# A change to a kernel

A Trainium2 kernel in raw Bass. Each change is traced through the code before it is run; then its result is given, and at the end why.

## The inputs

From the reference program:

~~~python
D_MODEL = 1024
BATCH = 1
SEQ = 2048
DEPTH = 1
DEC_BATCH = 1
DEC_SEQ = 32
PAST_LEN = 1024
CHUNK = 64
D_MIX = D_MODEL
ML_HEADS = 4
ML_DIM = 128
ML_WIDTH = ML_HEADS * ML_DIM
SB_HEADS = 8
SB_DIM = 64
SB_WIDTH = SB_HEADS * SB_DIM
Q_BLOCK = 128
D_FF = 2816
CONV_W = 3
EPS = 1e-6
SPLIT_SIZES = (ML_WIDTH, ML_WIDTH, ML_WIDTH, ML_WIDTH, ML_HEADS, ML_HEADS, SB_WIDTH, SB_WIDTH, SB_WIDTH)
D_IN = 4 * ML_WIDTH + 2 * ML_HEADS + 3 * SB_WIDTH
kernel_name = "hymba_mlstm_stickbreaking_convffn_step"
_drawn_inputs = setup_inputs
def setup_inputs(seed: int = 0) -> dict:
    key = jax.random.key(seed)
    ks = jax.random.split(key, 32)
    nrm = lambda k, shape: jax.random.normal(k, shape, jnp.float32)
    return {
        "x_prompt": nrm(ks[0], (BATCH, SEQ, D_MODEL)),
        "x_sample": nrm(ks[1], (DEC_BATCH, DEC_SEQ, D_MODEL)),
        "c_prompt": nrm(ks[2], (BATCH, D_MODEL)),
        "c_sample": nrm(ks[3], (DEC_BATCH, D_MODEL)),
        "state_mlstm_c": 0.1 * nrm(ks[4], (DEPTH, DEC_BATCH, ML_HEADS, ML_DIM, ML_DIM)),
        "state_mlstm_n": 0.5 * nrm(ks[5], (DEPTH, DEC_BATCH, ML_HEADS, ML_DIM)),
        "state_mlstm_m": 0.5 * nrm(ks[6], (DEPTH, DEC_BATCH, ML_HEADS)),
        "cache_sb_k": nrm(ks[7], (DEPTH, DEC_BATCH, PAST_LEN, SB_HEADS, SB_DIM)),
        "cache_sb_v": nrm(ks[8], (DEPTH, DEC_BATCH, PAST_LEN, SB_HEADS, SB_DIM)),
        "state_ffn_conv": nrm(ks[9], (DEPTH, DEC_BATCH, CONV_W - 1, 2 * D_FF)),
        "w_ada": 0.5 * D_MODEL ** -0.5 * nrm(ks[10], (DEPTH, D_MODEL, 6 * D_MODEL)),
        "b_ada": 0.01 * nrm(ks[11], (DEPTH, 6 * D_MODEL)),
        "norm1_w": 1.0 + 0.02 * nrm(ks[12], (DEPTH, D_MODEL)),
        "w_in": D_MODEL ** -0.5 * nrm(ks[13], (DEPTH, D_MODEL, D_IN)),
        "b_ig": 0.1 * nrm(ks[14], (DEPTH, ML_HEADS)),
        "b_fg": 3.0 + 0.5 * nrm(ks[15], (DEPTH, ML_HEADS)),
        "ml_norm_w": 1.0 + 0.02 * nrm(ks[16], (DEPTH, ML_HEADS, ML_DIM)),
        "sb_q_norm_w": 1.0 + 0.02 * nrm(ks[17], (DEPTH, SB_DIM)),
        "sb_k_norm_w": 1.0 + 0.02 * nrm(ks[18], (DEPTH, SB_DIM)),
        "sb_out_norm_w": 1.0 + 0.02 * nrm(ks[19], (DEPTH, SB_WIDTH)),
        "w_out": D_MIX ** -0.5 * nrm(ks[20], (DEPTH, D_MIX, D_MODEL)),
        "norm2_w": 1.0 + 0.02 * nrm(ks[21], (DEPTH, D_MODEL)),
        "w_up": D_MODEL ** -0.5 * nrm(ks[22], (DEPTH, D_MODEL, 2 * D_FF)),
        "w_conv": CONV_W ** -0.5 * nrm(ks[23], (DEPTH, CONV_W, 2 * D_FF)),
        "b_conv": 0.01 * nrm(ks[24], (DEPTH, 2 * D_FF)),
        "w_down": D_FF ** -0.5 * nrm(ks[25], (DEPTH, D_FF, D_MODEL)),
    }
def setup_inputs(seed=0):
    import zlib
    import numpy as np
    out = dict(_drawn_inputs(seed))
    spreads = {}
    factors = {'cache_sb_k': 4.362,
     'b_fg': 2.693,
     'ml_norm_w': 8.0,
     'sb_q_norm_w': 8.0,
     'sb_k_norm_w': 2.823,
     'sb_out_norm_w': 8.0,
     'norm2_w': 2.784,
     'b_conv': 8.0}
    for name, (base, spread) in spreads.items():
        noise = np.random.default_rng([zlib.crc32(name.encode()), seed]).standard_normal(out[name].shape)
        drawn = base * np.exp(spread * noise) if base else spread * noise
        out[name] = __import__('jax').numpy.asarray(drawn.astype(out[name].dtype))
    for name, factor in factors.items():
        out[name] = (out[name] * factor).astype(out[name].dtype)
    return out
~~~

## The kernel

This version passes the check below. Parts that the changes do not touch are left out, as marked.

~~~python
from contextlib import ExitStack
import numpy as np
import concourse.bass as bass
from concourse import mybir
F32 = mybir.dt.float32
F32R = mybir.dt.float32r
ACT = mybir.ActivationFunctionType
ALU = mybir.AluOpType
AX = mybir.AxisListType
P = 128
D = 1024
KD = D // P
SEQ, DEC, PAST = 2048, 32, 1024
NPT = SEQ // P
NT = NPT + 1
TOK = NT * P
MH, MD = 4, 128
SH, SD = 8, 64
W5 = 512
# ... lines 20 to 24 left out
NMOD = 2 * KD
# ... lines 26 to 32 left out
def at_least(eng, sem, value):
    if not (isinstance(value, int) and value <= 0):
        eng.wait_ge(sem, value)
def tok(t):
    return bass.ds(t * P, P)
class Kernel:
    def __init__(self, nc, ctx, dram):
        self.nc, self.ctx, self.d = nc, ctx, dram
        self.nsem, self.own = 0, []
    def sem(self, name):
        self.nsem += 1
        self.own.append(self.nc.alloc_semaphore(f"{name}_{self.nsem}"))
        return self.own[-1]
    def end_phase(self):
        self.nc.clear_and_free_semaphores(self.own)
        self.own = []
        self.nc.all_engine_barrier()
    def sems(self, *names):
        return [self.sem(n) for n in names]
# ... lines 52 to 54 left out
def sbuf(nc, ctx, name, shape, dt=F32):
    return ctx.enter_context(nc.sbuf_tensor(name, shape, dt))
def psum(nc, ctx, name, shape):
    return ctx.enter_context(nc.psum_tensor(name, shape, F32))
def modulation(k, c):
    nc, d = k.nc, k.d
    loaded, bias_in, zero, sig_ready, silu_ready, mod_psum, rows_ready, mod_turned, mod_ready, scale1, lead = k.sems(
        "c_loaded", "bias_loaded", "zeroed", "sigmoid_ready", "silu_ready", "mod_summed", "mod_rows_ready", "mod_turned",
        "mod_ready", "scale_ready", "scale_plus_one")
    NCH = NMOD // 4
# ... lines 65 to 70 left out
        rows = sbuf(nc, s, "mod_rows", [2, NCH, W5])
        bias = sbuf(nc, s, "b_ada_rows", [2, NCH * W5])
# ... lines 73 to 110 left out
            nc.gpsimd.tensor_copy(c["tri_r"][:], c["tri"][:]).then_inc(zero, 1)
            nc.gpsimd.tensor_copy(c["far_r"][:], c["far"][:]).then_inc(zero, 1)
            nc.gpsimd.tensor_copy(c["ident_r"][:], c["ident"][:]).then_inc(zero, 1)
# ... lines 114 to 146 left out
                mm = nc.tensor.transpose(pt[:, j], rows[:, j // 4, j % 4 * P:(j % 4 + 1) * P], c["ident"][0:2, 0:2])
# ... lines 148 to 163 left out
def normalise(k, c, src, scale, shift0, hH, hL, name="a"):
    nc, d = k.nc, k.d
    NX = 4
    x_in = [k.sem(f"x_loaded{n}") for n in range(NX)]
# ... lines 168 to 180 left out
            def load(i):
                at_least(sp, x_turned, i.t - NX + 1)
                sp.dma_start(x[:, i.j], src[tok(i.t), :]).then_inc(x_in[i.j], 16)
# ... lines 184 to 239 left out
            def turn(i):
                pe.wait_ge(x_scaled, i.t + 1)
                at_least(pe, act_part, i.t - 1)
                for kk in range(KD):
                    mm = nc.tensor.transpose(pT[:, i.u, kk * P:(kk + 1) * P], x[:, i.j, kk * P:(kk + 1) * P],
                                             c["ident"][:])
                mm.then_inc(x_turned, 1)
            turns_of_four(pe, turn)
def project(k, c, hH, hL, w_dram, group0, n_groups, out_dram, normed):
    nc, d = k.nc, k.d
    NB, NS, NR, NW = 5 if normed else 6, 4, 4, 11 if normed else 12
    raw_in = [k.sem(f"w_raw_loaded{n}") for n in range(NR)]
    w_high, w_low, w_used, summed, taken = k.sems("w_high", "w_low", "w_used", "projected", "psum_taken")
    stored = [k.sem(f"proj_stored{n}") for n in range(NS)]
    if normed:
        squared, reduced, std_ready, rstd_ready, scaled, weighted, norm_in, q_scaled, turned, turn_taken = k.sems(
            "squared", "reduced", "std_ready", "rstd_ready", "scaled", "weighted", "norm_w_loaded", "q_weight_scaled",
            "qk_turned", "turn_taken")
# ... lines 258 to 260 left out
    with ExitStack() as s:
# ... lines 262 to 280 left out
        def _(sp):
            def load(g, kk, first=False):
                if not (first and kk < NR):
                    sp.wait_ge(w_low, g * KD + kk - NR + 1)
                sp.dma_start(raw[:, kk % NR],
                             w_dram[bass.ds(group0 + g, 1), kk * P:(kk + 1) * P, :].rearrange("o p n -> (o p) n")
                             ).then_inc(raw_in[kk % NR], 16)
            def group(g, last):
                for t in range(NT):
# ... lines 290 to 292 left out
                    dst = out_dram[bass.ds(group0 + g, 1), t * P:(t + 1) * P, :].rearrange("o p n -> (o p) n")
# ... lines 294 to 303 left out
        def _(act):
            def split(g, kk, free=False):
                act.wait_ge(raw_in[kk % NR], 16 * (g * (KD // NR) + kk // NR + 1))
                if not free and kk < AHEAD:
                    act.wait_ge(summed, (g - 1) * NT)
                elif not free:
                    act.wait_ge(w_used, (g - 1) * (KD - AHEAD) + kk - AHEAD + 1)
                nc.scalar.activation(wH[:, slot(act, g, kk), :], raw[:, kk % NR].unsqueeze(1),
                                     ACT.Copy).then_inc(w_high, 1)
# ... lines 313 to 320 left out
            def std(g, t):
                act.wait_ge(reduced, g * NT + t + 1)
                nc.scalar.activation(nst[:, t % 2, 1], nst[:, t % 2, 0], ACT.Sqrt, bias=c["eps"][:],
                                     scale=1.0 / SD).then_inc(std_ready, 1)
# ... lines 325 to 351 left out
        def _(pool):
            if normed:
                pool.dma_start(nw[:], d["sb_norms"]).then_inc(norm_in, 16)
            def store_turned(n):
                g, t = n // NT, n % NT
                pool.wait_ge(turn_taken, n + 1)
                dst = d["qk_T"][g, :, :, t * P:(t + 1) * P].rearrange("(j a) e t -> (a e) j t", a=2)
# ... lines 359 to 384 left out
        if normed:
            @block.vector
            def _(dve):
# ... lines 388 to 390 left out
                with dve.Fori(0, n_groups) as g:
                    for t in range(NT):
# ... lines 393 to 406 left out
                        nc.vector.tensor_tensor(heads, heads, nw[:, bass.ds(g, 1), :].to_broadcast([P, SH, SD]),
                                                ALU.mult).then_inc(weighted, 1)
        @block.tensor
        def _(pe):
# ... lines 411 to 430 left out
            def turn(n):
                pe.wait_ge(weighted, n + 1)
                at_least(pe, turn_taken, n)
                for j in range(4):
                    mm = nc.tensor.transpose(pT[:, j], stage[:, n % NT % NS, j * P:(j + 1) * P], c["ident"][:])
                mm.then_inc(turned, 1)
            group(0, True)
            if normed:
                group(1, False)
                turn(2 * NT - 2)
                turn(2 * NT - 1)
            elif n_groups > 1:
                with pe.Fori(1, n_groups) as g:
                    group(g, False)
def project_gates(k, c, hH, hL):
    nc, d = k.nc, k.d
    raw_in, high, low, summed, taken, stored = k.sems("wg_loaded", "wg_high", "wg_low", "gates_summed", "gates_taken",
                                                      "gates_stored")
    spans = [(n * W5, W5) for n in range(SEQ // W5)] + [(SEQ, P)]
    with ExitStack() as s:
        raw = sbuf(nc, s, "graw", [P, KD, 8])
        wH = sbuf(nc, s, "gwH", [P, KD, 8], F32R)
        wL = sbuf(nc, s, "gwL", [P, KD, 8], F32R)
        out = sbuf(nc, s, "gout", [8, TOK])
        acc = psum(nc, s, "gacc", [8, 5, W5])
        block = s.enter_context(nc.Block())
        @block.sync
        def _(sp):
            sp.dma_start(raw[:], d["w_gate"].rearrange("(k p) n -> p k n", p=P)).then_inc(raw_in, 16)
            sp.wait_ge(taken, len(spans))
            sp.dma_start(d["gates_d"], out[:]).then_inc(stored, 16)
            sp.wait_ge(stored, 16)
        @block.vector
        def _(dve):
            dve.wait_ge(raw_in, 16)
            nc.vector.tensor_copy(wH[:], raw[:]).then_inc(high, 1)
            dve.wait_ge(high, 1)
            nc.vector.tensor_tensor(wL[:], raw[:], wH[:].bitcast(F32), ALU.subtract).then_inc(low, 1)
            for n, (a, w) in enumerate(spans):
                dve.wait_ge(summed, n + 1)
                nc.vector.tensor_copy(out[:, a:a + w], acc[:, n, 0:w]).then_inc(taken, 1)
        @block.tensor
        def _(pe):
            pe.wait_ge(low, 1)
            for n, (a, w) in enumerate(spans):
                for kk in range(KD):
                    for m, (wt, h) in enumerate(((wH, hH), (wH, hL), (wL, hH))):
# ... lines 478 to 748 stand in the diff
    qk_high, qk_low, qk_turned, qk_taken, v_in, v_high, v_low, w_in = k.sems(
        "qk_high", "qk_low", "qk_turned", "qk_taken", "v_loaded", "v_high", "v_low", "w_out_loaded")
    (q_in, k_in, z_ready, z_bound, e_ready, l_ready, sp_raw, sp_ready, high, low, later_ready, z_full, a_ready, ah_ready,
     al_ready, av_done, zeroed, o_taken, folded, fold_taken, stored) = k.sems(
        "q_loaded", "k_loaded", "z_ready", "z_bounded", "exp_ready", "ln_ready", "softplus_raw", "softplus_ready",
        "softplus_high", "softplus_low", "later_sum_ready", "exponent_ready", "a_ready", "a_high", "a_low", "av_done",
        "zeroed", "o_taken", "o_folded", "fold_taken", "o_stored")
    with ExitStack() as s:
        q = sbuf(nc, s, "bq", [P, 2, SH, P], F32R)
        K = sbuf(nc, s, "bK", [P, N, SH, P], F32R)
        V = sbuf(nc, s, "bV", [P, N, SH, 2, SD], F32R)
        xq = sbuf(nc, s, "bxq", [P, SH, SD])
        xk = sbuf(nc, s, "bxk", [P, N, W5])
        xv = sbuf(nc, s, "bxv", [P, N, W5])
        parts = sbuf(nc, s, "bparts", [P, 2, SH, 3, SD], F32R)
        ring = {n: sbuf(nc, s, f"b{n}", [P, 2, W], dt) for n, dt in (
            ("E", F32), ("L", F32), ("SP", F32), ("SH", F32R), ("SL", F32R), ("A", F32), ("AH", F32R), ("AL", F32R),
            ("CA", F32))}
        Osb = sbuf(nc, s, "bO", [P, W])
        out = sbuf(nc, s, "bout", [P, W5])
        Z = psum(nc, s, "b_z", [P, NZ, W5])
        O = psum(nc, s, "b_out", [P, W5])
        F = psum(nc, s, "b_fold", [DEC, W5])
        pT = psum(nc, s, "b_turn", [P, 2, 4, P])
        block = s.enter_context(nc.Block())
        heads = lambda ap: ap.rearrange("p (h t) -> p h t", t=DEC)
        over_heads = lambda ap: ap[:, 0:DEC].unsqueeze(1).to_broadcast([P, SH, DEC])
        col = lambda h: slice(h * DEC, (h + 1) * DEC)
        @block.sync
        def _(sp):
            own = tok(NPT)
            sp.dma_start(xq[:].rearrange("p h e -> p (h e)"), d["proj_out"][5, own, :]).then_inc(q_in, 16)
            for x, g, cache, sem in ((xk, 6, "past_k", k_in), (xv, 3, "past_v", v_in)):
                sp.dma_start(x[:, 0], d["proj_out"][g, own, :]).then_inc(sem, 16)
                sp.dma_start(x[:, 1:], d[cache].rearrange("(b p) n -> p b n", p=P)).then_inc(sem, 16)
            sp.dma_start(w_out[:], d["w_out"].rearrange("(k p) n -> p k n", p=P)).then_inc(w_in, 16)
            sp.wait_ge(w_in, 16)
            sp.wait_ge(fold_taken, 1)
            sp.dma_start(d["o_d"][SEQ:, :], out[:]).then_inc(stored, 16)
            sp.wait_ge(stored, 16)
# ... lines 789 to 791 left out
        turns += [(n, half, 0, K[:, n, 4 * half:4 * half + 4]) for n in range(N) for half in range(2)]
        turns_of = lambda i: range(0, 4) if i == 0 else range(2 * i + 2, 2 * i + 4)
        @block.scalar
        def _(act):
            def parts_high(i):
# ... lines 797 to 802 left out
                src = xq[:] if i == 0 else xk[:, i - 1].rearrange("p (h e) -> p h e", e=SD)
# ... lines 804 to 807 left out
            for i in range(N + 1):
                if i < N:
                    parts_high(i + 1)
                for n in turns_of(i):
                    act.wait_ge(qk_turned, n + 1)
                    nc.scalar.activation(turns[n][3], pT[:, n % 2], ACT.Copy).then_inc(qk_taken, 1)
            act.preload_act_table_set("natural_log_exp_and_others")
            for m in range(N + 1):
                if m < N:
                    act.wait_ge(z_bound, m + 1)
                    at = ring["E"][:, m % 2]
                    nc.scalar.activation(at, at, ACT.Exp).then_inc(e_ready, 1)
                    act.wait_ge(e_ready, m + 1)
# ... lines 821 to 832 left out
        def _(dve):
            v = nc.vector
            def bound(m):
                dve.wait_ge(z_ready, m + 1)
                if m >= 2:
                    dve.wait_ge(l_ready, m - 1)
                v.tensor_scalar(ring["E"][:, m % 2], Z[:, m % NZ, 0:W], 41.0, None, ALU.min).then_inc(z_bound, 1)
            for i in range(N + 1):
                src = xq[:] if i == 0 else xk[:, i - 1].rearrange("p (h e) -> p h e", e=SD)
# ... lines 842 to 857 left out
                v.tensor_tensor(at, ring["L"][:, m % 2], Z[:, m % NZ, 0:W], ALU.max).then_inc(sp_raw, 1)
                if m == 0:
                    dve.wait_ge(sp_raw, 1)
                    v.tensor_tensor(heads(at), heads(at), over_heads(c["keep"]), ALU.mult).then_inc(sp_ready, 1)
# ... lines 862 to 864 left out
                v.tensor_tensor(ring["SL"][:, m % 2], at, ring["SH"][:, m % 2].bitcast(F32), ALU.subtract).then_inc(low, 1)
# ... lines 866 to 869 left out
                v.tensor_tensor(ring["AL"][:, m % 2], ring["A"][:, m % 2], ring["AH"][:, m % 2].bitcast(F32),
                                ALU.subtract).then_inc(al_ready, 1)
# ... lines 872 to 889 left out
                g.tensor_copy(ring["SH"][:, m % 2], ring["SP"][:, m % 2]).then_inc(high, 1)
# ... lines 891 to 893 left out
                g.tensor_tensor(ring["CA"][:, (m + 1) % 2], ring["CA"][:, m % 2], ring["SP"][:, m % 2],
                                ALU.add).then_inc(later_ready, 1)
        @block.tensor
        def _(pe):
            mm = nc.tensor.matmul
            go = dict(start=False, stop=True, skip_group_check=True)
            def z(m):
                if m >= NZ:
                    pe.wait_ge(ah_ready, m - NZ + 1)
                for h in range(SH):
                    for part in range(2):
                        op = mm(Z[:, m % NZ, col(h)], K[:, blk(m), h], q[:, part, h, 0:DEC],
                                start=(h == 0 and part == 0), stop=(part == 1), skip_group_check=True)
                op.then_inc(z_ready, 1)
            def av(m):
                for n, (src, sem) in enumerate((("AH", ah_ready), ("AL", al_ready))):
                    pe.wait_ge(sem, m + 1)
                    for h in range(SH):
                        op = mm(O[:, col(h)], V[:, blk(m), h].rearrange("p n e -> p (n e)"), ring[src][:, m % 2, col(h)],
                                start=(m == 0 and n == 0 and h == 0), stop=(m == N - 1 and n == 1),
                                skip_group_check=True)
                op.then_inc(av_done, 1)
# ... lines 916 to 946 left out
            for h in range(SH):
                op = mm(F[:, h * SD:(h + 1) * SD], Osb[:, col(h)], c["fold"][:], start=(h == 0), stop=True,
                        skip_group_check=True)
            op.then_inc(folded, 1)
def gate_rows(k, c, gc, dec):
    nc, d = k.nc, k.d
    (loaded, mask_ready, biased, abs_ready, e_ready, l_ready, lf_ready, padded, b_ready, m_ready, mp_ready, u_ready, args_ready,
     w_ready, stored, zeroed, turned, taken, dec_args, dec_sum) = k.sems(
# ... lines 955 to 957 left out
    with ExitStack() as s:
        def row(name):
            return sbuf(nc, s, name, [MH, NT, P])
        IG, FG, AB, LF, B, M, U, G, cm = map(row, ("rIG", "rFG", "rAB", "rLF", "rB", "rM", "rU", "rG", "rcm"))
# ... lines 962 to 965 left out
        W = sbuf(nc, s, "rW", [96, NT, P])
# ... lines 967 to 1053 left out
                mm = nc.tensor.transpose(pw[:, n // 5, (n % 5) * 96:(n % 5 + 1) * 96], W[:, n], c["ident"][0:96, 0:96])
            mm.then_inc(turned, 1)
            pe.wait_ge(dec_args, 1)
            nc.tensor.matmul(pd[:, 0:NT * MH], c["nones"][0:MH, :], dd[:].rearrange("h n g -> h (n g)"),
                             start=True, stop=True).then_inc(dec_sum, 1)
def mlstm(k, c, gc, dec):
    nc, d = k.nc, k.d
    MA = MD + 1
    qkv_in = [k.sem("qkv_loaded0"), k.sem("qkv_loaded1")]
    ug_in = [k.sem("ug_loaded0"), k.sem("ug_loaded1")]
    stored = [k.sem("h_stored0"), k.sem("h_stored1")]
# ... lines 1065 to 1074 left out
    NM = 6 * KD - NMOD
# ... lines 1076 to 1078 left out
        bias = sbuf(nc, s, "mbias", [2, NM * P])
# ... lines 1080 to 1087 left out
        T = sbuf(nc, s, "mT", [P, 2, 3, MH, P])
# ... lines 1089 to 1091 left out
        C = [sbuf(nc, s, "mC0", [P, MH, MA]), sbuf(nc, s, "mC1", [P, MH, MA])]
# ... lines 1093 to 1148 left out
            def body(t, u, r, first):
                pool.wait_ge(h_ready, t + 1)
                pool.dma_start(d["h_d"][tok(t), :], H[:, u].rearrange("p h e -> p (h e)")).then_inc(stored[u], 16)
# ... lines 1152 to 1322 left out
    x_in = [k.sem(f"tile_loaded{n}") for n in range(4)]
    res_in = [k.sem("residual_loaded0"), k.sem("residual_loaded1")]
    stored = [k.sem("x1_stored0"), k.sem("x1_stored1")]
# ... lines 1326 to 1357 left out
            def load(i):
                at_least(sp, turned, i.t - 3)
                sp.dma_start(y[:, i.j, 0:W5], d["h_d"][tok(i.t), :]).then_inc(x_in[i.j], 16)
                sp.dma_start(y[:, i.j, W5:], d["o_d"][tok(i.t), :]).then_inc(x_in[i.j], 16)
                sp.dma_start(o[:, i.j], d["proj_out"][4, tok(i.t), :]).then_inc(x_in[i.j], 16)
# ... lines 1363 to 1376 left out
            def store(i):
                pool.wait_ge(x1_ready, i.t + 1)
                pool.dma_start(d["x1_d"][tok(i.t), :], mix[:, i.u]).then_inc(stored[i.u], 16)
# ... lines 1380 to 1455 left out
            def turn(i):
                pe.wait_ge(y_ready, 2 * i.t + 2)
                at_least(pe, y_low, i.t - 1)
                for kk in range(KD):
                    mm = nc.tensor.transpose(pT[:, i.u, kk * P:(kk + 1) * P], y[:, i.j, kk * P:(kk + 1) * P],
                                             c["ident"][:])
                mm.then_inc(turned, 1)
# ... lines 1463 to 1479 left out
def ffn_up(k, c, hH, hL):
    nc, d = k.nc, k.d
    NV = 5
    WT = (SEQ + DEC) // NV
# ... lines 1484 to 1488 left out
     turned, ends_taken, ends_stored, history_set, stored) = k.sems(
# ... lines 1490 to 1497 left out
        V = sbuf(nc, s, "fV", [P, 2, SEQ + DEC])
# ... lines 1499 to 1513 left out
            def load(i, first):
                for j in range(2):
                    if not first:
                        sp.wait_ge(w_low, 2 * i + j - 1)
                    sp.dma_start(raw[:, j], d["w_up"].rearrange("(q p) n -> p q n", p=P)
                                 [:, :, bass.ds(j * FF + i * P, P)]).then_inc(raw_in[j], 16)
            def store(i):
                sp.wait_ge(act_ready, i + 1)
                sp.dma_start(d["act_d"][0:NPT, :, bass.ds(i, 1), :].rearrange("t p o e -> p t (o e)"),
                             V[:, 0, 0:SEQ].rearrange("p (t e) -> p t e", e=P)).then_inc(stored, 16)
                sp.dma_start(d["act_d"][NPT, :, bass.ds(i, 1), 0:DEC].rearrange("p o e -> p (o e)"),
                             V[:, 0, SEQ:]).then_inc(stored, 16)
# ... lines 1526 to 1537 left out
            def split(i, j, free=False):
                act.wait_ge(raw_in[j], 16 * i + 16)
                if not free:
                    act.wait_ge(up_done, NV * (2 * i + j - 1))
                nc.scalar.activation(wH[:, j], raw[:, j], ACT.Copy).then_inc(w_high, 1)
# ... lines 1543 to 1575 left out
            def body(i, first):
                for j in range(2):
                    pool.wait_ge(w_high, 2 * i + j + 1)
                    if not first:
                        pool.wait_ge(up_done, NV * (2 * i + j - 1))
                    nc.gpsimd.tensor_tensor(wL[:, j], raw[:, j], wH[:, j].bitcast(F32), ALU.subtract).then_inc(w_low, 1)
# ... lines 1582 to 1615 left out
            def body(i, first):
                if first:
                    dve.wait_ge(zeroed, 1)
                conv(i, 0, first)
                conv(i, 1, first)
                dve.wait_ge(silu_ready, i + 1)
                dve.wait_ge(conv_done, 2 * i + 2)
                v.tensor_tensor(V[:, 0], V[:, 0], V[:, 1], ALU.mult).then_inc(act_ready, 1)
# ... lines 1624 to 1653 left out
    x_in = [k.sem("x1_loaded0"), k.sem("x1_loaded1")]
    stored = [k.sem("y_stored0"), k.sem("y_stored1")]
    w_low = [k.sem("w_low_even"), k.sem("w_low_odd")]
    gate_in, w_high, w_used, a_high, a_low, down_done, gated, y_ready = k.sems(
        "gate_loaded", "w_high", "w_used", "act_high", "act_low", "down_done", "gated", "y_ready")
# ... lines 1659 to 1678 left out
        def half_tiles(eng, half, body, start=0):
# ... lines 1680 to 1693 left out
            def weights(half, kk):
                q = half * NF + kk
                if q >= NR:
                    sp.wait_ge(w_low[kk % 2], (q - NR) // 2 + 1)
                sp.dma_start(raw[:, q % NR], d["w_down"][kk * P:(kk + 1) * P, half * W5:(half + 1) * W5])\
                    .then_inc(raw_in[q % NR], 16)
# ... lines 1700 to 1725 left out
            def store(i):
                pool.wait_ge(y_ready, i.n + 1)
                pool.dma_start(d["y_out"][tok(i.t), i.cols], y[:, i.b]).then_inc(stored[i.b], 16)
# ... lines 1729 to 1885 left out
    cols = lambda a, n: f(np.asarray(a).reshape(n, P).T)
# ... lines 1887 to 1921 left out
    for n, rows in enumerate((slice(0, SEQ), slice(SEQ, SEQ + DEC))):
# ... lines 1923 to 1938 left out
~~~

## The check

Each version is built for the chip and then run in the instruction-level simulator with its race detector on. The run must end, and the outputs must be finite and agree with the reference within bounds. A version can fail by a data race, a semaphore race, a deadlock, NaN or inf, wrong values, a read of memory that it has not written, or a refusal by the build. The simulator fills memory that was never written with NaN and refuses most reads of bytes that still belong to an earlier tile.

## Change 1, to the kernel above

~~~diff
--- before.py
+++ after.py
@@ -478,271 +478,228 @@
                         mm = nc.tensor.matmul(acc[:, n, 0:w], wt[:, kk], h[:, kk, a:a + w],
                                               start=(kk == 0 and m == 0), stop=(kk == KD - 1 and m == 2))
                 mm.then_inc(summed, 1)
-LEADS = dict(A=-1, E=2, L=2, LO=0, SP=1, B=3, AL=-2, z=4, av=-3)
 def attention(k, c):
     nc, d = k.nc, k.d
-    NG = SEQ // W5
-    steps = [(T, b) for T in reversed(range(NG)) for b in reversed(range(4 * T + 4))]
-    N = len(steps)
-    NZ, R = 5, 4
-    x_in = [k.sem("qkv_loaded0"), k.sem("qkv_loaded1")]
-    (z_ready, e_ready, l_ready, sp_ready, high, low, later_ready, z_full, a_ready, ah_ready, al_ready, av_done,
-     o_taken, folded, fold_taken, raw_sp, z_bound, ops_high, ops_ready) = k.sems(
-        "z_ready", "exp_ready", "ln_ready", "softplus_ready", "softplus_high", "softplus_low", "later_sum_ready",
-        "exponent_ready", "a_ready", "a_high", "a_low", "av_done", "o_taken", "o_folded", "fold_taken", "softplus_raw",
-        "z_bounded", "operands_high", "operands_ready")
-    stored = [k.sem("o_stored0"), k.sem("o_stored1")]
+    NG, W4 = SEQ // W5, 4
+    chunks = [(h, i, g) for h in range(SH) for i in range(NPT) for g in reversed(range(i // W4 + 1))]
+    N, PER = len(chunks), len(chunks) // SH
+    NZ, NX, RS, RA, RO = 4, 2, 6, 3, 4
+    BOUND = 41.0
+    x_in = [k.sem("qk_loaded0"), k.sem("qk_loaded1")]
+    v_in = [k.sem("v_loaded0"), k.sem("v_loaded1")]
+    (ops_high, ops_ready, zero_set, z_ready, e_ready, bounded, l_ready, n_ready, c_ready, x_ready, turned, a_ready,
+     av_done, o_taken, low, folded) = k.sems(
+        "operands_high", "operands_ready", "zero_set", "z_ready", "exp_ready", "z_bounded", "ln_ready",
+        "softplus_ready", "later_sum_ready", "exponent_ready", "exponent_turned", "a_ready", "av_done", "o_taken", "operand_low", "z_folded")
+    stored = [k.sem(f"o_stored{n}") for n in range(RO)]
     with ExitStack() as s:
-        Q = sbuf(nc, s, "aq", [P, 2, SEQ], F32R)
-        K = sbuf(nc, s, "ak", [P, SEQ], F32R)
-        V = sbuf(nc, s, "av", [P, NPT, 2, SD], F32R)
+        Q = sbuf(nc, s, "aq", [P, 2, 2, SEQ], F32R)
+        K = sbuf(nc, s, "ak", [P, 2, SEQ], F32R)
+        V = sbuf(nc, s, "av", [P, 2, NPT, SD])
         xq = sbuf(nc, s, "axq", [P, 2, W5])
         xk = sbuf(nc, s, "axk", [P, 2, W5])
-        VF = sbuf(nc, s, "avf", [P, NPT, SD])
-        ring = {n: sbuf(nc, s, f"a{n}", [P, R, W5], dt) for n, dt in (
-            ("E", F32), ("L", F32), ("SP", F32), ("SH", F32R), ("SL", F32R), ("A", F32), ("AH", F32R), ("AL", F32R),
-            ("CA", F32))}
-        Osb = sbuf(nc, s, "aO", [P, 2, W5])
-        of = sbuf(nc, s, "aof", [P, 2, 4, SD])
+        S = sbuf(nc, s, "aS", [P, RS, W5])
+        C = sbuf(nc, s, "aC", [P, 2, SEQ + 1])
+        A = sbuf(nc, s, "aA", [P, RA, W5])
+        of = sbuf(nc, s, "aof", [P, RO, SD])
         Z = psum(nc, s, "a_z", [P, NZ, W5])
+        X = psum(nc, s, "a_x", [P, NX, W5])
         O = psum(nc, s, "a_out", [P, 2, W5])
-        F = psum(nc, s, "a_fold", [P, 4, SD])
         block = s.enter_context(nc.Block())
-        last = {m: T for m, (T, b) in enumerate(steps) if b == 0}
-        first = {m: T for m, (T, b) in enumerate(steps) if b == 4 * T + 3}
-        def cols(m):
-            T, b = steps[m]
-            return slice(max(0, b - 4 * T) * P, W5)
-        def own(m):
-            T, b = steps[m]
-            return slice((b - 4 * T) * P, (b - 4 * T + 1) * P) if b >= 4 * T else None
-        def at(name, m, span=None):
-            return ring[name][:, m % R, span or cols(m)]
-        def freed(eng, sem, h, m, depth=R):
-            at_least(eng, sem, h * N + m - depth + 1)
-        def splits(m):
-            return own(m) is not None or m % 3 == 0
-        n_splits = [sum(splits(x) for x in range(m + 1)) for m in range(N)]
-        def nth_split(h, m):
-            return h * n_splits[-1] + n_splits[m]
-        def before(h, m, depth):
-            if m >= depth:
-                return h, m - depth
-            return None if isinstance(h, int) and h == 0 else (h - 1, m - depth + N)
-        def wait_exps(eng, h, m):
-            if splits(m):
-                at_least(eng, ah_ready, nth_split(h, m))
-            else:
-                at_least(eng, a_ready, h * N + m + 1)
-        def pipeline(eng, ops):
-            def slots(h, span, back, ahead):
-                for n in span:
-                    for op, lead in ops:
-                        m = n + lead
-                        if 0 <= m < N:
-                            op(h, m)
-                        elif m < 0 and back:
-                            op(h - 1, m + N)
-                        elif m >= N and ahead:
-                            op(h + 1, m - N)
-            most, least = max(0, *(a for _, a in ops)), min(0, *(a for _, a in ops))
-            slots(0, range(-most, N), False, True)
-            with eng.Fori(1, SH - 1) as h:
-                slots(h, range(N), True, True)
-            slots(SH - 1, range(N - least), True, False)
-        def next_group(body):
-            def op(h, m):
-                if m in last and not (isinstance(h, int) and h == SH - 1):
-                    body(h + 1, NG - 1 - last[m], m)
+        def blocks(n):
+            h, i, g = chunks[n]
+            return range(W4 * g, min(W4 * g + W4, i + 1))
+        def width(n):
+            return len(blocks(n)) * P
+        def row(n):
+            h, i, g = chunks[n]
+            return h * NPT + i
+        def top(n):
+            h, i, g = chunks[n]
+            return g == i // W4
+        def last_of(r):
+            h, i = divmod(r, NPT)
+            return h * PER + sum(j // W4 + 1 for j in range(i + 1)) - 1
+        def by_act(n):
+            return n % 2 == 0
+        def part(ring, depth, n):
+            return ring[:, n % depth, 0:width(n)]
+        def carry(n):
+            h, i, g = chunks[n]
+            at = SEQ - (i + 1) * P + W4 * g * P
+            return C[:, row(n) % 2], at, at + width(n)
+        SPLITS = {4 + 6 * G: G for G in range(NG)}
+        def pipeline(*ops):
+            for step in range(-max(lead for _, lead in ops), N - min(lead for _, lead in ops)):
+                for op, lead in ops:
+                    if 0 <= step + lead < N:
+                        op(step + lead)
+        def next_head(body):
+            def op(n):
+                h, at = divmod(n, PER)
+                if at in SPLITS and h + 1 < SH:
+                    body(h + 1, SPLITS[at], at)
             return op
         @block.sync
         def _(sp):
-            def load(h, n):
-                G = NG - 1 - n
-                at_least(sp, ops_ready, h * NG + n - 1)
+            def load(h, G):
+                n = h * NG + G
+                at_least(sp, ops_ready, n - 1)
                 for x, which in ((xq, 0), (xk, 1)):
-                    src = d["qk_T"][which, bass.ds(h, 1), :, G * W5:(G + 1) * W5].rearrange("o e t -> (o e) t")
+                    src = d["qk_T"][which, h:h + 1, :, G * W5:(G + 1) * W5].rearrange("o e t -> (o e) t")
                     for half in range(2):
                         sp.dma_start(x[half * SD:(half + 1) * SD, n % 2], src).then_inc(x_in[n % 2], 16)
-                if not isinstance(h, int):
-                    sp.wait_ge(av_done, (h - 1) * N + max(m for m in last if last[m] == G) + 1)
-                sp.dma_start(VF[:, 4 * G:4 * G + 4], d["proj_out"][3, G * W5:(G + 1) * W5, bass.ds(h * SD, SD)]
-                             .rearrange("(b p) e -> p b e", p=P)).then_inc(x_in[n % 2], 16)
-            def store(h, n):
-                G = NG - 1 - n
-                sp.wait_ge(fold_taken, h * NG + n + 1)
-                dst = d["o_d"][bass.ds(G * W5, W5), bass.ds(h * SD, SD)].rearrange("(j p) e -> p j e", p=P)
-                sp.dma_start(dst, of[:, n % 2]).then_inc(stored[n % 2], 16)
-            for n in range(NG):
-                load(0, n)
-            with sp.Fori(0, SH - 1) as h:
-                for n in range(NG):
-                    load(h + 1, n)
-                    store(h, n)
-            for n in range(NG):
-                store(SH - 1, n)
-            for n in range(2):
-                sp.wait_ge(stored[n], 16 * SH * NG // 2)
+            def values(h):
+                at_least(sp, av_done, (h - 1) * PER)
+                sp.dma_start(V[:, h % 2], d["proj_out"][3, 0:SEQ, h * SD:(h + 1) * SD]
+                             .rearrange("(b p) e -> p b e", p=P)).then_inc(v_in[h % 2], 16)
+            def store(r):
+                h, i = divmod(r, NPT)
+                sp.wait_ge(o_taken, r + 1)
+                sp.dma_start(d["o_d"][tok(i), h * SD:(h + 1) * SD], of[:, r % RO]).then_inc(stored[r % RO], 16)
+            load(0, 0)
+            load(0, 1)
+            values(0)
+            load(0, 2)
+            load(0, 3)
+            for h in range(SH):
+                more = h + 1 < SH
+                if more:
+                    load(h + 1, 0)
+                    load(h + 1, 1)
+                    values(h + 1)
+                for i in range(NPT):
+                    store(h * NPT + i)
+                    if more and i in (7, 9):
+                        load(h + 1, 2 if i == 7 else 3)
+            for n in range(RO):
+                sp.wait_ge(stored[n], 16 * SH * NPT // RO)
         @block.scalar
         def _(act):
-            def E(h, m):
-                act.wait_ge(z_bound, h * N + m + 1)
-                nc.scalar.activation(at("E", m), at("E", m), ACT.Exp).then_inc(e_ready, 1)
-            def L(h, m):
-                act.wait_ge(e_ready, h * N + m + 1)
-                freed(act, raw_sp, h, m)
-                nc.scalar.activation(at("L", m), at("E", m), ACT.Ln, bias=1.0).then_inc(l_ready, 1)
-            def A(h, m):
-                act.wait_ge(z_full, h * N + m + 1)
-                old = before(h, m, R)
-                if old and splits(old[1]):
-                    act.wait_ge(al_ready, nth_split(*old))
-                freed(act, av_done, h, m)
-                nc.scalar.activation(at("A", m), Z[:, m % NZ, cols(m)], ACT.Exp).then_inc(a_ready, 1)
-                if splits(m):
-                    nc.scalar.activation(at("AH", m), Z[:, m % NZ, cols(m)], ACT.Exp).then_inc(ah_ready, 1)
-            def split(h, n, m=None):
-                G = NG - 1 - n
-                span = slice(G * W5, (G + 1) * W5)
-                act.wait_ge(x_in[n % 2], 80 * (h * (NG // 2) + n // 2 + 1))
-                if m is not None:
-                    act.wait_ge(av_done, (h - 1) * N + m + 1)
+            def E(n):
+                at = part(S, RS, n)
+                if by_act(n):
+                    act.wait_ge(z_ready, n + 1)
+                    at_least(act, turned, n - RS + 1)
+                    nc.scalar.activation(at, part(Z, NZ, n), ACT.Abs).then_inc(folded, 1)
+                    act.wait_ge(folded, n // 2 + 1)
+                else:
+                    act.wait_ge(bounded, n // 2 + 1)
+                nc.scalar.activation(at, at, ACT.Exp, scale=-1.0).then_inc(e_ready, 1)
+            def L(n):
+                at = part(S, RS, n)
+                act.wait_ge(e_ready, n + 1)
+                nc.scalar.activation(at, at, ACT.Ln, bias=1.0).then_inc(l_ready, 1)
+            def weights(n):
+                act.wait_ge(turned, n + 1)
+                at_least(act, av_done, n - RA + 1)
+                nc.scalar.activation(part(A, RA, n), part(X, NX, n), ACT.Exp).then_inc(a_ready, 1)
+            def split(h, G, at=0):
+                n, b, span = h * NG + G, h % 2, slice(G * W5, (G + 1) * W5)
+                act.wait_ge(x_in[n % 2], 64 * (n // 2 + 1))
+                at_least(act, z_ready, (h - 1) * PER)
                 cp = nc.scalar.activation
-                cp(K[:, span], xk[:, n % 2], ACT.Copy)
-                cp(Q[:, 0, span], xq[:, n % 2], ACT.Copy)
-                cp(Q[:, 1, span], xq[:, n % 2], ACT.Copy)
-                cp(V[:, 4 * G:4 * G + 4, 0, :], VF[:, 4 * G:4 * G + 4], ACT.Copy).then_inc(ops_high, 1)
+                cp(K[:, b, span], xk[:, n % 2], ACT.Copy)
+                cp(Q[:, b, 0, span], xq[:, n % 2], ACT.Copy)
+                cp(Q[:, b, 1, span], xq[:, n % 2], ACT.Copy).then_inc(ops_high, 1)
             act.preload_act_table_set("natural_log_exp_and_others")
-            for n in range(NG):
-                split(0, n)
-            pipeline(act, [(A, LEADS["A"]), (E, LEADS["E"]), (L, LEADS["L"]), (next_group(split), -4)])
+            for G in range(NG):
+                split(0, G)
+            pipeline((E, 2), (L, 1), (weights, -1), (next_head(split), 0))
         @block.vector
         def _(dve):
             v = nc.vector
-            def SP(h, m):
-                dve.wait_ge(l_ready, h * N + m + 1)
-                freed(dve, later_ready, h, m)
-                freed(dve, low, h, m)
-                v.tensor_tensor(at("SP", m), at("L", m), Z[:, m % NZ, cols(m)], ALU.max).then_inc(raw_sp, 1)
-                if own(m):
-                    dve.wait_ge(raw_sp, h * N + m + 1)
-                    v.tensor_tensor(at("SP", m, own(m)), at("SP", m, own(m)), c["keep"][:], ALU.mult).then_inc(sp_ready, 1)
-            def BOUND(h, m):
-                dve.wait_ge(z_ready, h * N + m + 1)
-                freed(dve, l_ready, h, m)
-                v.tensor_scalar(at("E", m), Z[:, m % NZ, cols(m)], 41.0, None, ALU.min).then_inc(z_bound, 1)
-            def LO(h, m):
-                dve.wait_ge(high, h * N + m + 1)
-                freed(dve, z_full, h, m)
-                v.tensor_tensor(at("SL", m), at("SP", m), at("SH", m).bitcast(F32), ALU.subtract).then_inc(low, 1)
-            def AL(h, m):
-                if not splits(m):
-                    return
-                dve.wait_ge(a_ready, h * N + m + 1)
-                dve.wait_ge(ah_ready, nth_split(h, m))
-                freed(dve, av_done, h, m)
-                v.tensor_tensor(at("AL", m), at("A", m), at("AH", m).bitcast(F32), ALU.subtract).then_inc(al_ready, 1)
-            def OUT(h, m):
-                if m in last:
-                    n = NG - 1 - last[m]
-                    dve.wait_ge(av_done, h * N + m + 1)
-                    at_least(dve, folded, h * NG + n - 1)
-                    v.tensor_copy(Osb[:, n % 2], O[:, n % 2]).then_inc(o_taken, 1)
-            def FOLDED(h, m):
-                if m in last:
-                    n = NG - 1 - last[m]
-                    dve.wait_ge(folded, h * NG + n + 1)
-                    at_least(dve, stored[n % 2], 16 * (h * (NG // 2) + n // 2))
-                    v.tensor_copy(of[:, n % 2], F[:]).then_inc(fold_taken, 1)
-            def split(h, n, m=None):
-                G = NG - 1 - n
-                span = slice(G * W5, (G + 1) * W5)
-                top, bottom = slice(0, SD), slice(SD, P)
-                dve.wait_ge(ops_high, h * NG + n + 1)
-                for dst, x, rows in ((K[:, span], xk[:, n % 2], bottom), (Q[:, 0, span], xq[:, n % 2], bottom),
-                                     (Q[:, 1, span], xq[:, n % 2], top)):
-                    v.tensor_tensor(dst[rows], x[rows], dst[rows].bitcast(F32), ALU.subtract)
-                blocks = slice(4 * G, 4 * G + 4)
-                v.tensor_tensor(V[:, blocks, 1, :], VF[:, blocks], V[:, blocks, 0, :].bitcast(F32),
-                                ALU.subtract).then_inc(ops_ready, 1)
-            for n in range(NG):
-                split(0, n)
-            pipeline(dve, [(SP, LEADS["SP"]), (LO, LEADS["LO"]), (BOUND, LEADS["B"]), (AL, LEADS["AL"]), (OUT, -4),
-                           (FOLDED, -6), (next_group(split), -5)])
+            def bound(n):
+                if not by_act(n):
+                    dve.wait_ge(z_ready, n + 1)
+                    at_least(dve, turned, n - RS + 1)
+                    v.tensor_scalar(part(S, RS, n), part(Z, NZ, n), -BOUND, None, ALU.max).then_inc(bounded, 1)
+            def softplus(n):
+                dve.wait_ge(l_ready, n + 1)
+                at = part(S, RS, n)
+                if by_act(n):
+                    v.scalar_tensor_tensor(out=at, in0=part(Z, NZ, n), scalar=0.0, in1=at, op0=ALU.min,
+                                           op1=ALU.subtract).then_inc(n_ready, 1)
+                else:
+                    v.scalar_tensor_tensor(out=at, in0=at, scalar=-1.0, in1=part(Z, NZ, n), op0=ALU.mult,
+                                           op1=ALU.min).then_inc(n_ready, 1)
+            def later(n):
+                buf, a, b = carry(n)
+                dve.wait_ge(n_ready, n + 1)
+                at_least(dve, c_ready, n)
+                if row(n) >= 2:
+                    dve.wait_ge(x_ready, last_of(row(n) - 2) + 1)
+                v.tensor_tensor_scan(buf[:, a:b][:, ::-1], part(S, RS, n)[:, ::-1], part(Z, NZ, n)[:, ::-1],
+                                     buf[:, b:b + 1], ALU.add, ALU.subtract).then_inc(c_ready, 1)
+            def out(n):
+                r = row(n)
+                if n == last_of(r):
+                    dve.wait_ge(av_done, n + 1)
+                    at_least(dve, stored[r % RO], 16 * (r // RO))
+                    v.tensor_copy(of[:, r % RO], O[:, r % 2, 0:SD]).then_inc(o_taken, 1)
+            dve.wait_ge(zero_set, 1)
+            pipeline((softplus, 0), (later, 0), (bound, 2), (out, -4))
         @block.gpsimd
         def _(pool):
-            ones = lambda n: c["one"][:].to_broadcast([P, n])
-            masked = [sum(own(x) is not None for x in range(m + 1)) for m in range(N)]
             tt = nc.gpsimd.tensor_tensor
-            def HI(h, m):
-                pool.wait_ge(raw_sp, h * N + m + 1)
-                at_least(pool, sp_ready, h * masked[-1] + masked[m])
-                freed(pool, z_full, h, m)
-                tt(at("SH", m), at("SP", m), ones(W5 - cols(m).start), ALU.mult).then_inc(high, 1)
-            def SUM(h, m):
-                at_least(pool, later_ready, h * N + m)
-                freed(pool, z_full, h, m + 1)
-                rest = slice(cols(m).start + (P if own(m) else 0), W5)
-                if own(m):
-                    op = tt(at("CA", m + 1, own(m)), at("SP", m, own(m)), ones(P), ALU.mult)
-                if rest.start < W5:
-                    op = tt(at("CA", m + 1, rest), at("CA", m, rest), at("SP", m, rest), ALU.add)
-                op.then_inc(later_ready, 1)
-            pipeline(pool, [(HI, 1), (SUM, 1)])
+            def exponent(n):
+                buf, a, b = carry(n)
+                pool.wait_ge(c_ready, n + 1)
+                at = part(S, RS, n)
+                tt(at, at, buf[:, a + 1:b + 1], ALU.add).then_inc(x_ready, 1)
+            def split(h, G, at=0):
+                n, b, span = h * NG + G, h % 2, slice(G * W5, (G + 1) * W5)
+                first, second = slice(0, SD), slice(SD, P)
+                pool.wait_ge(ops_high, n + 1)
+                at_least(pool, x_ready, 0 if h == 0 else (h - 1) * PER + at + 1)
+                for m, (dst, x, rows) in enumerate(((K[:, b, span], xk[:, n % 2], second),
+                                                    (Q[:, b, 0, span], xq[:, n % 2], second),
+                                                    (Q[:, b, 1, span], xq[:, n % 2], first))):
+                    at_least(pool, low, 2 * n + m if m else 0)
+                    tt(dst[rows], x[rows], dst[rows].bitcast(F32), ALU.subtract).then_inc(low if m < 2 else ops_ready, 1)
+                pool.wait_ge(ops_ready, n + 1)
+            nc.gpsimd.memset(C[:, :, SEQ:], 0.0).then_inc(zero_set, 1)
+            pool.wait_ge(zero_set, 1)
+            for G in range(NG):
+                split(0, G)
+            pipeline((exponent, 0), (next_head(split), 0))
         @block.tensor
         def _(pe):
-            go = dict(start=False, stop=True, skip_group_check=True)
-            def z(h, m):
-                T, b = steps[m]
-                if T == NG - 1 and b % 4 == 3:
-                    pe.wait_ge(ops_ready, h * NG + NG - b // 4)
-                old = before(h, m, NZ)
-                if old:
-                    wait_exps(pe, *old)
-                span = slice(4 * T * P + cols(m).start, 4 * T * P + W5)
-                for part in range(2):
-                    mm = nc.tensor.matmul(Z[:, m % NZ, cols(m)], K[:, b * P:(b + 1) * P], Q[:, part, span],
-                                          start=(part == 0), stop=(part == 1))
+            def z(n):
+                h, i, g = chunks[n]
+                b, to = h % 2, part(Z, NZ, n)
+                pe.wait_ge(ops_ready, h * NG + i // W4 + 1)
+                at_least(pe, c_ready, n - NZ + 1)
+                span = slice(g * W5, g * W5 + width(n))
+                for half in range(2):
+                    mm = nc.tensor.matmul(to, Q[:, b, half, i * P:(i + 1) * P], K[:, b, span], start=(half == 0),
+                                          stop=(half == 1), skip_group_check=True)
+                if top(n):
+                    mm = nc.tensor.matmul(to[:, width(n) - P:], c["far_r"][:], c["ident_r"][:], start=False, stop=True,
+                                          skip_group_check=True)
                 mm.then_inc(z_ready, 1)
-            def sub(h, m):
-                to = Z[:, m % NZ]
-                pe.wait_ge(raw_sp, h * N + m + 1)
-                if m not in first:
-                    rest = slice(cols(m).start + (P if own(m) else 0), W5)
-                    pe.wait_ge(later_ready, h * N + m)
-                    nc.tensor.matmul(to[:, rest], c["nones"][:], at("CA", m, rest), **go)
-                if own(m):
-                    nc.tensor.matmul(to[:, own(m)], c["ident_r"][:], c["far_r"][:], **go)
-                pe.wait_ge(high, h * N + m + 1)
-                nc.tensor.matmul(to[:, cols(m)], c["tri_r"][:], at("SH", m), **go)
-                pe.wait_ge(low, h * N + m + 1)
-                nc.tensor.matmul(to[:, cols(m)], c["tri_r"][:], at("SL", m), **go).then_inc(z_full, 1)
-            def av(h, m):
-                T, b = steps[m]
-                n = NG - 1 - T
-                if m in first:
-                    at_least(pe, o_taken, h * NG + n - 1)
-                wait_exps(pe, h, m)
-                if not splits(m):
-                    nc.tensor.matmul(O[0:SD, n % 2, cols(m)], VF[:, b], at("A", m), start=False, stop=(m in last),
-                                     skip_group_check=True).then_inc(av_done, 1)
-                    return
-                vb = V[:, b].rearrange("p n e -> p (n e)")
-                nc.tensor.matmul(O[:, n % 2, cols(m)], vb, at("AH", m), start=(m in first), stop=False,
-                                 skip_group_check=True)
-                pe.wait_ge(al_ready, nth_split(h, m))
-                nc.tensor.matmul(O[:, n % 2, cols(m)], vb, at("AL", m), start=False, stop=(m in last),
-                                 skip_group_check=True).then_inc(av_done, 1)
-            def fold(h, m):
-                if m in last:
-                    n = NG - 1 - last[m]
-                    pe.wait_ge(o_taken, h * NG + n + 1)
-                    at_least(pe, fold_taken, h * NG + n)
-                    for j in range(4):
-                        mm = nc.tensor.matmul(F[:, j, :], Osb[:, n % 2, j * P:(j + 1) * P], c["fold"][:],
-                                              start=(j == 0), stop=True, skip_group_check=True)
-                    mm.then_inc(folded, 1)
-            pipeline(pe, [(sub, 0), (av, LEADS["av"]), (z, LEADS["z"]), (fold, -5)])
+            def turn(n):
+                pe.wait_ge(x_ready, n + 1)
+                at_least(pe, a_ready, n - NX + 1)
+                src, to = part(S, RS, n), part(X, NX, n)
+                for j in range(len(blocks(n))):
+                    mm = nc.tensor.transpose(to[:, j * P:(j + 1) * P], src[:, j * P:(j + 1) * P], c["ident"][:])
+                mm.then_inc(turned, 1)
+            def av(n):
+                h, i, g = chunks[n]
+                r = row(n)
+                pe.wait_ge(a_ready, n + 1)
+                if top(n):
+                    at_least(pe, o_taken, r - 1)
+                    if i == 0:
+                        pe.wait_ge(v_in[h % 2], 16 * (h // 2 + 1))
+                weight = part(A, RA, n)
+                for j, b in enumerate(blocks(n)):
+                    mm = nc.tensor.matmul(O[:, r % 2, 0:SD], weight[:, j * P:(j + 1) * P], V[:, h % 2, b],
+                                          start=(top(n) and j == 0), stop=(g == 0 and j == len(blocks(n)) - 1),
+                                          skip_group_check=True)
+                mm.then_inc(av_done, 1)
+            pipeline((z, 3), (turn, -1), (av, -2))
 def attention_sample(k, c, w_out):
     nc, d = k.nc, k.d
     N, NZ, W = NPB + 1, 3, SH * DEC
~~~

### Trace

1. Hunks in order.
- `LEADS` and the `[key, query]` scheme are removed. `chunks` becomes (h, i, g) with g descending, and all `Fori` loops become plain Python loops.
- Semaphores are now x_in×2, v_in×2, sixteen single ones and stored×4.
- SBUF now holds Q, K and V doubled by head, plus xq, xk, S (6 slots), C `[P,2,2049]`, A (3) and of (4). PSUM holds Z 4, X 2, O 2.
- SP gets `load`, `values`, `store`. ScalarE gets `E`, `L`, `weights`, `split`. VectorE gets `bound`, `softplus`, `later`, `out`. Pool gets `exponent` and the low splits. PE gets `z`, `turn`, `av`.

2. Space. PSUM: 4+2+2 = 8 banks, against 5+2+1 before. SBUF per partition was 124,928 bytes. It is now Q 32,768 + K 16,384 + V 8,192 + x 8,192 + S 12,288 + C 16,392 + A 6,144 + of 1,024 = 101,384, so it shrinks.

3. Does the arithmetic hold? Even n: S = |z|, exp(-S), ln(1+S), then min(z,0) - S = logsig(z). Odd n: S = max(z,-41), then ln(1+exp(-S)), then min(-S, z) = logsig(z). The scan gives state = S + state - z, adding -softplus(z) per key. The exponent is S + C at the next key, which is the stick-breaking log weight. Exp's argument is at most 41, so nothing overflows.

4. Mask. Before, `ident_r` stationary and `far_r` moving gave far[key, query]. Now `far_r` stationary and `ident_r` moving gives its transpose, matching `[query, key]`. It goes to `to[:, width(n) - P:]`, the diagonal block of the top chunk. At a masked key S equals z exactly in both branches (ln(1+0)=0, or min(-41, z)=z). Could a huge S swallow the state? Masked keys are the last ones and the scan runs backwards, so the state is still 0 there and stays 0. The values of `far` stand in omitted lines; the old use implies large negatives.

5. Carry indices. i=5, g=1: blocks 4..5, width 256, at = 2048-768+512 = 1792, end 2048. g=0: at 1280, end 1792, and the initial is column 1792, the previous chunk's lowest result. i=0: 1920..2048. Column 2048 is memset by Pool; VectorE waits `zero_set`, and no scan writes it. `exponent` reads a+1..b, all written in this row or column 2048. Scan n writes below a_prev while exponent n-1 reads from a_prev+1, so they are disjoint. Reuse by row r waits `x_ready` for `last_of(row(n) - 2) + 1`.

6. S ring. Slot n%6 is rewritten by Abs or `bound` after `turned` ≥ n-5, so turn n-6 has read it. After that the chain is folded/bounded, e_ready, l_ready, n_ready, c_ready, x_ready, turned, each waited. Counts: n=0 folded 1, n=1 bounded 1, n=17 bounded 9, which is nine odd numbers up to 17. Good.

7. PSUM. Z: z(n) waits `c_ready` ≥ n-3, so scan n-4, the last reader, is done, and Abs precedes it through the chain. X: turn(n) waits `a_ready` ≥ n-1, so weights n-2 is done. A: weights(n) waits av n-3. O: the top chunk of row r waits `o_taken` ≥ r-1, so row r-2 is copied. The start flag is only on the first matmul of a row, and each O row has its own bank, so no other group clears its bits. The Trainium skill's PSUM page makes `first_mm` clear the whole bank, which suits this layout.

8. Operands. Each VectorE op has one PSUM tensor (Z) and one SBUF tensor. Pool touches only S, C, K, Q and x, all SBUF. A and V are both F32, and the F32R operands pair with F32R. The reverse slices have step -1; nothing printed shows whether the builder takes `[::-1]`, though the hardware permits a negative step. Abs sits in every table set by the ScalarE page, so the preloaded set serves it.

9. Matmul shapes. `turn` gives [key, query]; `av` uses it as stationary [128 keys, 128 queries] with V[keys, 64], giving [query, 64], stored straight to `o_d[tok(i), ...]`. Q and K halves: K=[kh;kl], Q0=[qh;ql], Q1=[ql;qh]; the two matmuls sum all four products.

10. Splits. Four DMAs per load give 64, and the waits are 64·(n//2+1). Load n waits `ops_ready` ≥ n-1, so Pool's split n-2 (after ScalarE's by `ops_high`) has read the buffer. K/Q buffer h%2: ScalarE waits `z_ready` ≥ (h-1)·40, all z of heads up to h-2. For `low`: n=1 waits 3 then 4, matching two increments per split. z waits `ops_ready` ≥ 4h + i//4 + 1, which covers keys up to i//4.

11. V: `values(h+1)` waits `av_done` ≥ 40h, the end of head h-1, the last user of that half. `v_in` 16·(h//2+1) is met by one DMA each.

12. Deadlock at step s? PE: z(s+3), turn(s-1), av(s-2). ScalarE: E(s+2), L(s+1), weights(s-1). VectorE: softplus(s), later(s), bound(s+2), out(s-4). E(s+2) odd needs bound(s+2) of VectorE step s, which needs L(s) of ScalarE step s-1. weights(s-1) needs turn(s-1) at PE step s, behind z(s+3), which needs c of s-1. In one-chunk rows, av(n) at PE step n+2 needs out(n-2) at VectorE step n+2, whose bound(n+4) needs z(n+4) at PE step n+1. No cycle.

13. SP in that order? ScalarE's split at position 4 of head h needs load(h+1,0), behind store of row 16h-1, taken at VectorE step 40h+3; that needs nothing from ScalarE step 40h+4. Split G=2 at 16 needs load 2, after store row 7 (last chunk 11, out at step 15). Split G=3 at 22 needs row 9 (last chunk 17, step 21). Each is one step earlier: tight but acyclic. Pool at position 4 waits for ScalarE's split, whose predecessor weights(3) needs exponent(3), already issued.

14. Stores: `out` waits stored[r%4] ≥ 16·(r//4), and the final wait is 16·32 = 512, so all 128 stores are counted.

15. Accuracy: cancellation in S - z is about 1e-6 per odd-chunk key. Logits are wide here, so weights vanish after few keys and the error cannot build up where it matters.

16. Weighing: no fault found. The riskiest new access is the reversed scan over C with a carried initial, closed by `at_least(dve, c_ready, n)` and the `last_of(row(n) - 2) + 1` wait. The remaining doubts are builder acceptance of the reversed views and the tolerance. The forecast is a pass.

Verdict before the run: it passes the check (chance of passing: 82 in 100).

### Result

The version passed the check. It also gave the right result on a Trainium2 chip.

## Why change 1 passed

A near version failed with a data race:

~~~text
PsumBankConflict: PSUM bank conflict (core 0): DVE READ(a_out) and the earlier PE WRITE(a_out) both use PSUM bank 6, partitions 0-31, and nothing orders them: the earlier instruction is PE instruction #3325 and engine DVE is only synchronized with PE instructions through #3317.
Prior Instruction I-11783 :  PE Matmult out=[dt.float32@a_out_set+64:[[128, 128], [1, 64]]] in=[dt.float32@av_set+64:[[2048, 128], [1, 64]], dt.float32@aA_set+640:[[1536, 128], [1, 128]]] start_tensor_calc=False stop_tensor_calc=True tile_size=(128, 128) tile_position=(0, 0)  update:S[av_done_89]++1
[cut]
~~~

From that version to this one:

~~~diff
--- before.py
+++ after.py
@@ -505,5 +505,5 @@
         Z = psum(nc, s, "a_z", [P, NZ, W5])
         X = psum(nc, s, "a_x", [P, NX, W5])
-        O = psum(nc, s, "a_out", [P, 2, SD])
+        O = psum(nc, s, "a_out", [P, 2, W5])
         block = s.enter_context(nc.Block())
         def blocks(n):
@@ -637,5 +637,5 @@
                     dve.wait_ge(av_done, n + 1)
                     at_least(dve, stored[r % RO], 16 * (r // RO))
-                    v.tensor_copy(of[:, r % RO], O[:, r % 2]).then_inc(o_taken, 1)
+                    v.tensor_copy(of[:, r % RO], O[:, r % 2, 0:SD]).then_inc(o_taken, 1)
             dve.wait_ge(zero_set, 1)
             pipeline((softplus, 0), (later, 0), (bound, 2), (out, -4))
@@ -696,5 +696,5 @@
                 weight = part(A, RA, n)
                 for j, b in enumerate(blocks(n)):
-                    mm = nc.tensor.matmul(O[:, r % 2], weight[:, j * P:(j + 1) * P], V[:, h % 2, b],
+                    mm = nc.tensor.matmul(O[:, r % 2, 0:SD], weight[:, j * P:(j + 1) * P], V[:, h % 2, b],
                                           start=(top(n) and j == 0), stop=(g == 0 and j == len(blocks(n)) - 1),
                                           skip_group_check=True)
~~~

`out(n)` makes VectorE read row r's half of `O` after `av_done`. PE does not wait for that copy before row r+1: `at_least(pe, o_taken, r - 1)` demands only the copy of the row two before the one that `av` starts, which for row r+1 is row r-1. So the read of row r can overlap the matmuls of row r+1.

`O = psum(nc, s, "a_out", [P, 2, W5])` keeps this safe. Each half is 512 × 4 = 2,048 bytes, one whole bank, and row r+2, which reuses row r's bank, waits for row r's copy.

The near version's `[P, 2, SD]` makes a half 256 bytes, so both halves lie in bank 6. The message names a DVE read and a PE write at `a_out_set+64`, the second half. Operands `aA_set+640` and `av_set+64` with the stop flag fit block 1 of i = 1. The bytes read are not printed; likely they are row i = 0. The count agrees: after that row's single matmul, PE issues three for `z`, three transposes and two for `av`, eight in all, from #3317 to #3325.

The deciding rule is in the message and in the Trainium skill's PSUM page: two engines may not use one bank and quadrant together, even at disjoint columns. The page records wrong reads and status 1004 on trn2; the near version on a chip is not run.

The trace in hindsight. Step 7 comes nearest: it counts the `o_taken` wait rightly and says "each O row has its own bank", but gives cleared bits as the reason. A read of one row beside a write of the next, the real risk, is never asked, and step 16 ranks the scan first.

Step 8 is false in "Each VectorE op has one PSUM tensor (Z) and one SBUF tensor": `out` reads `O`, and `bound` has no SBUF tensor input.

Step 15 is false in "per odd-chunk key": the scan subtracts `Z` in every chunk. Its claim about vanishing weights is a guess.

Step 4 leaned on the left-out values of `far`. The pass settles the mask, the reversed views and the tolerance. The other counts hold on recount, 101,384 bytes and 40 chunks per head included.

To carry over. When a change alternates halves of a PSUM tensor between a TensorE writer and a VectorE reader, compute each half's bytes: unless a wait orders the two engines, halves that share a quadrant must lie in different 2 KiB banks, and disjoint columns are not enough.
